# A change to a kernel

A Trainium2 kernel in raw Bass. Each change is traced through the code before it is run; then its result is given, and at the end why.

## The inputs

From the reference program:

~~~python
D_MODEL = 1024
BATCH = 1
SEQ = 1024
DEPTH = 1
MLA_HEADS = 8
MLA_NOPE = 64
MLA_ROPE = 32
MLA_V = 64
MLA_QK = MLA_NOPE + MLA_ROPE
MLA_Q_RANK = 256
MLA_KV_RANK = 128
RET_HEADS = 4
RET_DK = 64
RET_DV = 128
CHUNK = 128
Q_BLOCK = 128
D_FF = 4 * D_MODEL
ROPE_BASE = 10000.0
EPS = 1e-5
MLA_WIDTH = MLA_HEADS * MLA_V
RET_WIDTH = RET_HEADS * RET_DV
MIX_WIDTH = MLA_WIDTH + RET_WIDTH
ALPHA = (2.0 * DEPTH) ** 0.25
BETA = (8.0 * DEPTH) ** -0.25
IN_SPLITS = (MLA_Q_RANK, MLA_KV_RANK, MLA_ROPE,
             RET_HEADS * RET_DK, RET_HEADS * RET_DK, RET_WIDTH, RET_WIDTH)
IN_WIDTH = sum(IN_SPLITS)
IN_OFFSETS = tuple(int(v) for v in np.cumsum(IN_SPLITS)[:-1])
DEPTH_2 = 2
GRID_W = 64
CTX_LEN = 256
EPS_2 = 1e-6
A_WIDTH = D_MODEL // 2
A_CONV_W = 31
B_GROUPS = 4
B_WIDTH = D_MODEL // 2
B_GROUP_DIM = B_WIDTH // B_GROUPS
C_WIDTH = D_MODEL // 2
C_CONV_W = 3
HEAD_DIM = 64
N_Q_HEADS = (D_MODEL // 2) // HEAD_DIM
N_KV_HEADS = max(N_Q_HEADS // 4, 1)
WINDOW = 128
def setup_inputs(seed=0):
    out = dict(first_inputs(seed))
    for name, value in second_inputs(seed + 1).items():
        if name != "x":
            out[name + "_2"] = value
    return out
def setup_inputs(seed=0):
    import zlib
    import numpy as np
    out = dict(_drawn_inputs(seed))
    spreads = {}
    factors = {'ln_in_b': 2.671,
     'b_ada': 5.873,
     'mla_q_norm': 8.0,
     'w_uq': 7.744,
     'mla_kv_norm': 8.0,
     'ret_gn_g': 8.0,
     'ret_gn_b': 8.0,
     'ln1_b': 2.723,
     'ln2_b': 2.805,
     'ctx_2': 44.679,
     'c_ctx_2': 3.06,
     'e_norm_2': 8.0,
     'e_b_mod_2': 5.225,
     'e_a_conv_b_2': 8.0,
     'e_a_ln_g_2': 8.0,
     'e_a_ln_b_2': 8.0,
     'e_a_pw_b_2': 8.0,
     'o_norm_2': 7.707,
     'o_b_mod_2': 3.638,
     'o_sink_2': 8.0,
     'final_norm_2': 24.638}
    for name, (base, spread) in spreads.items():
        noise = np.random.default_rng([zlib.crc32(name.encode()), seed]).standard_normal(out[name].shape)
        drawn = base * np.exp(spread * noise) if base else spread * noise
        out[name] = __import__('jax').numpy.asarray(drawn.astype(out[name].dtype))
    for name, factor in factors.items():
        out[name] = (out[name] * factor).astype(out[name].dtype)
    return out
~~~

## The kernel

This version passes the check below. Parts that the changes do not touch are left out, as marked.

~~~python
from contextlib import ExitStack
import concourse.bass as bass
import numpy as np
from concourse import mybir
F32 = mybir.dt.float32
F32R = mybir.dt.float32r
BF16 = mybir.dt.bfloat16
I32 = mybir.dt.int32
ALU = mybir.AluOpType
ACT = mybir.ActivationFunctionType
AX = mybir.AxisListType
P = 128
D = 1024
KT = D // P
# ... lines 15 to 21 stand in the diff
N_Q, HEAD = 8, 64
GRID_W = 64
CONV_W = 31
PAD = CONV_W // 2
EPS_1, EPS_2 = 1e-5, 1e-6
ALPHA = 2.0 ** 0.25
IN_KR = 320
# ... lines 29 to 39 left out
VEC, _at = {}, 0
for _name, _n in VEC_PARTS:
    VEC[_name] = _at
    _at += _n
N_VEC = _at
def shape_constants():
# ... lines 46 to 93 left out
    for length in (SEQ, CTX):
        tiles = []
        for parity in range(2):
            for m in range(length // 2 // P):
                l = 2 * (m * P + np.arange(P)) + parity
                a = 2 * np.pi * (np.outer(l, np.arange(length // 2)) % length) / length
                tiles.append(np.concatenate([np.cos(a), np.sin(a)], 1))
        out[f"dft_{length}"] = np.concatenate(tiles).astype(np.float32)
    return out
def mask_constants():
    q, k = np.arange(P)[:, None], np.arange(P)[None, :]
    return np.concatenate([np.eye(P), np.where(k > q, NEG, 0.0), np.where(k < q, NEG, 0.0)], 1).astype(np.float32)
# ... lines 106 to 112 stand in the diff
        current = [0]
        def S(name):
            mine = named.setdefault(current[0], {})
            if name not in mine:
                mine[name] = banks_of_signals[current[0] % 2][len(mine)]
            return mine[name]
        def whole(name):
            return ctx.enter_context(nc.semaphore(name))
# ... lines 121 to 124 left out
        X = at("X", [P, KT, SEQ], F32, 0)
        RAW = [at(f"RAW{s}", [P, KT, P], F32, 32 * kb + 4 * kb * s) for s in range(2)]
        WH = [at(f"WH{s}", [P, KT, P], F32R, 40 * kb + 4 * kb * s) for s in range(2)]
        WL = [at(f"WL{s}", [P, KT, P], F32R, 48 * kb + 4 * kb * s) for s in range(2)]
        small = [56 * kb]
        def keep(name, shape, dt):
            n = int(np.prod(shape[1:])) * (2 if dt == BF16 else 4)
            t = at(name, shape, dt, small[0])
            small[0] += (n + 31) // 32 * 32
            return t
        IDENT = keep("IDENT", [P, P], F32)
        ONES = keep("ONES", [P, P], F32)
        MASKS = keep("MASKS", [P, 3 * P], BF16)
        V = keep("V", [P, N_VEC], F32)
        MODA = keep("MODA", [P, 48], F32)
        MODE = keep("MODE", [P, 24, 2], F32)
        MODO = keep("MODO", [P, 24, 2], F32)
        CACT = keep("CACT", [P, 8], F32)
        C2ACT = keep("C2ACT", [P, 8, 2], F32)
        GS = keep("GS", [P, 2, 8, 2], F32)
        KC = keep("KC", [P, CTX], F32)
        VC = keep("VC", [P, 2, P], F32)
        BNS = keep("BNS", [P, 8, 4, 6], F32)
# ... lines 148 to 153 stand in the diff
        def Z(name, shape, dt, offset_kb):
            return at(name, shape, dt, z0 + int(offset_kb * kb))
        HH = Z("HH", [P, KT, SEQ], F32R, 80)
        HL = Z("HL", [P, KT, SEQ], F32R, 112)
        T32 = [Z(f"T32_{s}", [P, SEQ], F32, 72 + 4 * s) for s in range(2)]
        G = [ctx.enter_context(nc.psum_tensor(f"G{s}", [P, 1024], F32)) for s in range(2)]
        M = [ctx.enter_context(nc.psum_tensor(f"M{s}", [P, 1024], F32)) for s in range(2)]
        raw_loaded = [whole(f"raw_loaded{s}") for s in range(2)]
        raw_used = [whole(f"raw_used{s}") for s in range(2)]
        w_split = [whole(f"w_split{s}") for s in range(2)]
        unit_done = [whole(f"unit_done{s}") for s in range(2)]
        unit_freed = [whole(f"unit_freed{s}") for s in range(2)]
        left = {k: whole(f"stages_left_by_{k}") for k in ("act", "pe", "dve")}
        w_high = whole("w_high")
        split_begun = whole("split_begun")
        q_half = whole("q_half")
        moved = whole("moved")
        def vec(name, i=0, n=1):
            return V[:, VEC[name] + i:VEC[name] + i + n]
        stages = []
        count = {"raw": 0, "unit": 0, "dma": 0}
        def stage(name, progs, raw=None, units=0, dmas=(), per_unit=1):
            n_raw = sum(2 * n for n, _ in raw or [])
            stages.append(dict(name=name, progs=progs, raw=raw or [], r0=count["raw"], u0=count["unit"],
                               units=units, per_unit=per_unit, dmas=list(dmas), dma_end=count["dma"] + 16 * len(dmas)))
            count["raw"] += n_raw
            count["unit"] += units
            count["dma"] += 16 * len(dmas)
        def info(name):
            return next(s for s in stages if s["name"] == name)
        def cols(w, c0):
            return lambda s, i: w[:, bass.ds(c0 + i * 256 + s * P, P)].rearrange("(k p) n -> p k n", p=P)
        def load_unit(sp, r2, s, src, view):
            need(sp, raw_used[s], r2)
            sp.dma_start(view, src).then_inc(raw_loaded[s], 16)
        def split_unit(pool, s, r2, u2):
            pool.wait_ge(raw_loaded[s], r2 * 16 + 16)
            need(pool, unit_done[s], u2)
            pool.sem_inc(split_begun, 1)
            pool.tensor_scalar(WH[s][:], RAW[s][:], 1.0, 0.0, ALU.mult, ALU.add).then_inc(w_high, 1)
            pool.wait_ge(w_high, u2 * 2 + s + 1)
            need(pool, w_split[s], u2)
            pool.tensor_tensor(WL[s][:], RAW[s][:], WH[s][:].bitcast(F32), ALU.subtract).then_inc(w_split[s], 1)
            pool.wait_ge(w_split[s], u2 + 1)
            pool.sem_inc(raw_used[s], 1)
# ... lines 199 to 201 left out
        def gemm_unit(pe, s, u2, T, acts, order=range(KT), ready=None):
            hi, lo = acts
# ... lines 204 to 216 left out
        def lead_in(name, T, signal, tiles=range(KT), freed=None):
            def first_unit(pe):
                ready = {k: (S(signal), i + 1) for i, k in enumerate(tiles)}
                if freed:
                    pe.wait_ge(S(freed[0]), freed[1])
                gemm_unit(pe, 0, info(name)["u0"] // 2, T, (HH, HL),
                          [k for k in range(KT) if k not in ready] + list(tiles), ready)
            return first_unit
        def gemm_pairs(pe, u0, n_pairs, T, acts, after=None, led=False):
# ... lines 226 to 232 left out
        def turns(eng, n, body):
            body(0)
            if n > 1:
                with eng.Fori(1, n) as i:
                    body(i)
        def need(eng, signal, value):
            if not isinstance(value, int) or value > 0:
                eng.wait_ge(signal, value)
        def unit_ready(eng, U):
            eng.wait_ge(unit_done[U % 2], U // 2 + 1)
        MP = Z("MP", [P, KT, P], F32, 72)
        MS = [Z(f"MS{s}", [P, 2, P], F32, 76 + s) for s in range(2)]
        def mod_begin(dve):
            dve.sem_inc(S("mod_rows"), 1)
            for s in range(2):
                dve.sem_inc(S(f"mod_read{s}"), 1)
# ... lines 249 to 260 left out
        def mod_sum(pe, s, n, width):
            pe.wait_ge(S(f"mod_part{s}"), n + 1)
            pe.wait_ge(S(f"mod_read{s}"), n + 1)
            for c in range(width):
                m = pe.matmul(M[s][:, c:c + 1], MS[s][:, c, :], ONES[:, 0:1], start=True, stop=True)
            m.then_inc(S(f"mod_sum{s}"), 1)
        def mod_add(dve, s, n, dst, bias):
            dve.wait_ge(S(f"mod_sum{s}"), n + 1)
            dve.tensor_scalar(dst, M[s][:, 0:dst.shape[-1]], bias, None, ALU.add).then_inc(S(f"mod_read{s}"), 1)
# ... lines 270 to 285 left out
        def h_act(act, tag, ready, T, src, scale, shift, hh=None):
            for f in range(KT):
                act.wait_ge(ready, f + 1)
                if f >= 2:
                    act.wait_ge(S(tag + "_lo"), f - 1)
                act.activation(T32[f % 2][:, :T], src(f), ACT.Identity, bias=shift(f),
                               scale=scale(f)).then_inc(S(tag + "_t32"), 1)
                act.wait_ge(S(tag + "_t32"), f + 1)
                act.activation(HH[:, f, :T], T32[f % 2][:, :T], ACT.Copy).then_inc(S(tag + "_hi"), 1)
        def h_low(dve, tag, f, T):
            dve.wait_ge(S(tag + "_hi"), f + 1)
            dve.tensor_tensor(HL[:, f, :T], T32[f % 2][:, :T], HH[:, f, :T].bitcast(F32),
                              ALU.subtract).then_inc(S(tag + "_lo"), 1)
# ... lines 299 to 338 left out
            dve.tensor_tensor(MODA[:, 0:16], G[0][:, 0:16], vec("b_ada", 0, 16), ALU.add).then_inc(S("mod_in"), 1)
# ... lines 340 to 349 left out
            dve.tensor_tensor(MODA[:, 16:24], G[1][:, 0:8], vec("b_ada", 16, 8), ALU.add).then_inc(S("mod_in"), 1)
# ... lines 351 to 661 left out
        VH = [Z(f"VH{s}", [P, NT, MLA_V], F32, 48 + 2 * s) for s in range(2)]
# ... lines 663 to 667 left out
        SCALE_M = MLA_QK ** -0.5
        causal, before = MASKS[:, P:2 * P], MASKS[:, 2 * P:3 * P]
        identb = MASKS[:, 0:P]
        PARTS = [("q", 0), ("q", 1), ("swap", 0), ("k", 0), ("swap", 1), ("k", 1), ("v", 0)]
        N_PARTS = len(PARTS)
        PART = M[1][:, 512:1024]
        MNEG, MSUM, MRDEN, MMAX = [Z(n, [P, 2, NT], F32, 95.5 + 0.0625 * j)
# ... lines 675 to 836 left out
        def turn_stage(tag, att, tile0, gate=None, tmp=None):
# ... lines 838 to 859 left out
            def act_(act):
                for j in range(4):
                    act.wait_ge(S(tag + "_out"), j + 1)
                    act.activation(HH[:, tile0 + j, :], tmp[j % 2][:], ACT.Copy).then_inc(S(tag + "_hi"), 1)
# ... lines 864 to 869 left out
        NSQ = [Z(f"NSQ{s}", [P, SEQ], F32, 4 * s) for s in range(2)]
        NR = Z("NR", [P, SEQ], F32, 8)
        def out_stage(name, w, T, X_, gate, led, squares, first_ada=None):
            along = first_ada is not None
            def gather(dve, f):
                src = [NSQ[i % 2][:, :T] if squares else X_[:, i, :T] for i in range(KT)]
                if squares:
                    dve.wait_ge(S(name + "_sq"), f + 1)
                else:
                    U = info(name)["u0"] + f
# ... lines 880 to 886 left out
            def dve_(dve):
# ... lines 888 to 901 left out
            def act_(act):
                u0 = info(name)["u0"]
                for f in range(KT if squares else 0):
                    act.wait_ge(unit_freed[(u0 + f) % 2], (u0 + f) // 2 + 1)
                    if f >= 2:
                        act.wait_ge(S(name + "_acc"), max(f - 2, 1))
                    act.activation(NSQ[f % 2][:, :T], X_[:, f, :T], ACT.Square).then_inc(S(name + "_sq"), 1)
            def pe_(pe):
                gemm_pairs(pe, info(name)["u0"], 4, T, (HH, HL), led=True,
                           after=late_sum if along else None)
                if along:
                    mod_sum(pe, 1, 3, 1)
            def sp_(sp, r0):
                with_ada(sp, r0, KT, lambda j: w[:, j * P:(j + 1) * P].rearrange("(k p) n -> p k n", p=P), first_ada)
            progs = dict(lead=lead_in(name, T, *led), pe=pe_, dve=dve_, act=act_)
            if along:
# ... lines 918 to 925 stand in the diff
            for k in range(len(tiles)):
                if ready:
                    pe.wait_ge(ready, k + 1)
                for n in range(nt):
                    m = pe.matmul(dst[:, n * w:(n + 1) * w], ONES[:], tiles[k][:, n * w:(n + 1) * w],
                                  start=(k == 0), stop=(k == len(tiles) - 1))
# ... lines 932 to 934 left out
        def norm_stage(tag, X_, T, mean, eps, finish_dve, finish_act, n_tiles=KT, sq=NSQ, r=NR, gathered=False,
                       dmas=()):
            tiles = [X_[:, f, :T] for f in range(n_tiles)]
            width = n_tiles * P
            squares = mean or not gathered
            def pe_(pe):
                if mean:
                    ones_sum(pe, M[0], T, [r] if gathered else tiles).then_inc(S(tag + "_mean"), 1)
                if squares:
                    ones_sum(pe, M[1], T, [sq[k % 2] for k in range(n_tiles)], ready=S(tag + "_sq"),
                             used=S(tag + "_squ")).then_inc(S(tag + "_var"), 1)
                else:
                    ones_sum(pe, M[1], T, [r]).then_inc(S(tag + "_var"), 1)
            def dve_(dve):
                if mean:
                    dve.wait_ge(S(tag + "_mean"), 1)
                    for f in range(n_tiles):
                        dve.scalar_tensor_tensor(out=tiles[f], in0=M[0][:, :T], scalar=-1.0 / width, in1=tiles[f],
                                                 op0=ALU.mult, op1=ALU.add).then_inc(S(tag + "_c"), 1)
                dve.wait_ge(S(tag + "_sd"), 1)
                dve.reciprocal(r[:, :T], r[:, :T]).then_inc(S(tag + "_r"), 1)
                dve.wait_ge(S(tag + "_r"), 1)
                finish_dve(dve, tag, r)
            def act_(act):
                for f in range(n_tiles if squares else 0):
                    if mean:
                        act.wait_ge(S(tag + "_c"), f + 1)
                    if f >= 2:
                        act.wait_ge(S(tag + "_squ"), f - 1)
                    act.activation(sq[f % 2][:, :T], tiles[f], ACT.Square).then_inc(S(tag + "_sq"), 1)
                act.wait_ge(S(tag + "_var"), 1)
                act.activation(r[:, :T], M[1][:, :T], ACT.Sqrt, bias=vec(eps), scale=1.0 / width)\
# ... lines 967 to 1099 stand in the diff
            def dve_(dve, tag, r):
                for f in range(KT + 1):
                    if f < KT:
                        if f >= 2:
                            dve.wait_ge(S(tag + "_t32"), f - 1)
                        dve.tensor_tensor(XN[f % 2][:], X_[:, f, :T], r[:, :T], ALU.mult).then_inc(S(tag + "_xn"), 1)
                    if f:
                        h_low(dve, tag, f - 1, T)
            def act_(act, tag):
                h_act(act, tag, S(tag + "_xn"), T, lambda f: XN[f % 2][:], lambda f: GS[:, layer, f, c:c + 1],
                      lambda f: mod[:, f, c:c + 1])
# ... lines 1111 to 1114 left out
        def even_layer(tag, X_, T, c, r_known=None):
            rms_h(tag + "n", X_, T, 0, c, gathered=False, r_known=r_known)
            w = T + 2 * PAD
            U = Z(tag + "U", [P, 4, w], F32, 0)
            GA = Z(tag + "GA", [P, 4, T], F32, 17)
            VB = Z(tag + "VB", [P, 4, T], F32, 33)
            GB = Z(tag + "GB", [P, 4, T], F32, 49)
# ... lines 1122 to 1126 left out
            def conv(dve, a, b):
                for q in range(a, b):
                    j, k = divmod(q, CONV_W)
                    src, wk = U[:, j, k:k + T], V[:, VEC["conv_w"] + j * CONV_W + k:VEC["conv_w"] + j * CONV_W + k + 1]
# ... lines 1131 to 1182 left out
            FW = Z(tag + "FW", [P, 4, P], F32, 96)
            DFTD = Z(tag + "DFTD", [P, 256], F32, 98)
# ... lines 1185 to 1288 left out
            stage(fn, dict(act=fo_act, pe=fo_pe, dve=fo_dve, sp_free=fo_sp), raw=[(n_tok // 2, None)],
                  dmas=[(FW[:], A["e_b_fw"].rearrange("g d e -> d g e")), (DFTD[:], A["dft_d"])])
            def ln_dve(dve, t_, r):
                for j in range(4):
                    dve.tensor_tensor(U[:, j, 0:T], U[:, j, 0:T], r[:, :T], ALU.mult).then_inc(S(t_ + "_xn"), 1)
            def ln_act(act, t_):
                for j in range(4):
                    act.wait_ge(S(t_ + "_xn"), j + 1)
                    act.activation(U[:, j, 0:T], U[:, j, 0:T], ACT.Silu, bias=vec("a_ln_b", j),
                                   scale=vec("a_ln_g", j)).then_inc(S(t_ + "_s"), 1)
# ... lines 1299 to 1302 left out
            def pw_pe(pe):
                r0 = info(pn)["r0"]
# ... lines 1305 to 1313 left out
            def pw_dve(dve):
                r0 = info(pn)["r0"]
                for j in range(4):
                    dve.wait_ge(raw_used[j % 2], (r0 + j) // 2 + 1)
                    dve.scalar_tensor_tensor(out=GA[:, j, :], in0=G[j % 2][:, :T], scalar=vec("pw_b", j),
                                             in1=GA[:, j, :], op0=ALU.add, op1=ALU.mult).then_inc(S(pn + "_g"), 1)
                    dve.wait_ge(S(pn + "_hi"), j + 1)
                    dve.tensor_tensor(HL[:, j, :T], GA[:, j, :], HH[:, j, :T].bitcast(F32),
                                      ALU.subtract).then_inc(S(pn + "_lo"), 1)
            def pw_act(act):
                for j in range(4):
                    act.wait_ge(S(pn + "_g"), j + 1)
                    act.activation(HH[:, j, :T], GA[:, j, :], ACT.Copy).then_inc(S(pn + "_hi"), 1)
            def pw_sp(sp, r0):
                for j in range(4):
                    load_unit(sp, (r0 + j) // 2, j % 2,
                              A["e_a_pw_w"][:, j * P:(j + 1) * P].rearrange("(k p) n -> p k n", p=P),
                              RAW[j % 2][:, 0:4, :])
            stage(pn, dict(act=pw_act, pe=pw_pe, dve=pw_dve, sp_free=pw_sp), raw=[(2, None)])
            out_stage(tag + "out", A["e_w_out"], T, X_, lambda f: MODE[:, 16 + f, c:c + 1],
                      (pn + "_lo", range(4), (pn + "_g", 3)), squares=True)
# ... lines 1335 to 1341 stand in the diff
                for f in range(2 * q, 2 * q + 2):
                    for t in range(2):
                        m = pe.transpose(M[q % 2][:, 256 * (f % 2) + t * P:256 * (f % 2) + (t + 1) * P],
                                         CT[:, t, f * P:(f + 1) * P], IDENT[:])
                m.then_inc(S("cin_tr"), 1)
        def cin_dve(dve):
# ... lines 1348 to 1351 left out
        def cin_act(act):
            act.wait_ge(S("er_sum"), 1)
            act.activation(ER[:], G[0][:], ACT.Sqrt, bias=vec("eps2"), scale=1.0 / D).then_inc(S("er_sd"), 1)
# ... lines 1355 to 1378 left out
        SX = Z("SX", [P, 4, SEQ + 2], F32, 0)
        CB = Z("CB", [P, 4, SEQ], F32, 16.25)
        OQ = Z("OQ", [P, 4, SEQ], F32, 32.25)
        OK = Z("OK", [P, SEQ], F32, 48.25)
        OV = Z("OV", [P, SEQ], F32, 52.25)
# ... lines 1384 to 1389 left out
        def odd_act(act):
            u0 = info("odd")["u0"]
            for j in range(26):
                kind = odd_units[j][0]
# ... lines 1394 to 1451 left out
        WC, WS = Z("WC", [P, SEQ], F32, 96), Z("WS", [P, SEQ], F32, 100)
        OTMP = Z("OTMP", [P, SEQ], F32, 104)
        SWAPW = Z("SWAPW", [P, P], F32, 108)
# ... lines 1455 to 1484 left out
            def low(j):
                src, hi, lo = split_parts(j)
                dve.wait_ge(S("oj_hi"), j + 1)
                dve.tensor_tensor(lo, src, hi[:].bitcast(F32), ALU.subtract).then_inc(S("oj_lo"), 1)
# ... lines 1489 to 1536 left out
        WNEG, WSUM, WSINK, WRDEN = [Z(n, [P, 2, N_Q], F32, 106 + 0.0625 * i)
# ... lines 1538 to 1540 left out
        SCALE_W = HEAD ** -0.5
# ... lines 1542 to 1762 left out
        "ln1_g": tiles(g["ln1_g"]), "ln1_b": tiles(g["ln1_b"]), "ln2_g": tiles(g["ln2_g"]),
        "ln2_b": tiles(g["ln2_b"]), "e_norm": tiles(g["e_norm_2"]), "o_norm": tiles(g["o_norm_2"]),
        "b_ada": tiles(g["b_ada"]), "e_b": tiles(g["e_b_mod_2"]),
        "o_b": tiles(g["o_b_mod_2"]), "q_norm": tiles(g["mla_q_norm"]), "kv_norm": tiles(g["mla_kv_norm"]),
# ... lines 1767 to 1795 left out
~~~

## The check

Each version is built for the chip and then run in the instruction-level simulator with its race detector on. The run must end, and the outputs must be finite and agree with the reference within bounds. A version can fail by a data race, a semaphore race, a deadlock, NaN or inf, wrong values, a read of memory that it has not written, or a refusal by the build. The simulator fills memory that was never written with NaN and refuses most reads of bytes that still belong to an earlier tile.

## Change 1, to the kernel above

~~~diff
--- before.py
+++ after.py
@@ -15,7 +15,6 @@
 SEQ = 1024
 CTX = 256
 D_FF = 4096
-N_CHUNK = D_FF // D
 MLA_HEADS, NOPE, ROPE, MLA_V = 8, 64, 32, 64
 MLA_QK = NOPE + ROPE
 RET_HEADS, RET_DK = 4, 64
@@ -106,7 +105,7 @@
 def build_program(nc, A, out):
     ctx = ExitStack()
     with ctx:
-        BANK = 40
+        BANK = 56
         banks_of_signals = [[ctx.enter_context(nc.semaphore(f"stage_signal_{b}_{i}")) for i in range(BANK)]
                             for b in range(2)]
         named = {}
@@ -148,6 +147,7 @@
         MV = keep("MV", [P, 32, 2], F32)
         SD = keep("SD", [P, 32], F32)
         RS = keep("RS", [P, 32], F32)
+        GSL, BSL = keep("GSL", [P, 8], F32), keep("BSL", [P, 8], F32)
         assert small[0] <= 64 * kb, small[0]
         z0 = small[0]
         assert base + z0 + 144 * kb <= 229368, base + z0 + 144 * kb
@@ -918,8 +918,6 @@
                 stage(name, dict(sp_free=sp_, **progs), raw=[(8, None)], units=8, per_unit=2)
             else:
                 stage(name, progs, raw=[(4, cols(w, 0))], units=8)
-        out_stage("wout", A["w_out"], SEQ, X, lambda f: MODA[:, 16 + f:17 + f],
-                  ("mturn_lo", range(4)), squares=False, first_ada=40)
         def ones_sum(pe, dst, T, tiles, ready=None, used=None):
             nt = max(1, T // 512)
             w = T // nt
@@ -967,133 +965,392 @@
                    .then_inc(S(tag + "_sd"), 1)
                 finish_act(act, tag)
             stage(tag, dict(act=act_, pe=pe_, dve=dve_), dmas=dmas)
+        def half(h):
+            return slice(512 * h, 512 * h + 512)
+        N_F = 5
+        FHT = [Z(f"FHT{i}", [P, SEQ], F32R, 4 * i) for i in range(N_F)]
+        FLT = [Z(f"FLT{i}", [P, SEQ], F32R, 20 + 4 * i) for i in range(N_F)]
+        T2 = [Z(f"T2_{s}", [P, SEQ], F32, 40 + 4 * s) for s in range(2)]
+        HSQ = [Z(f"HSQ{s}", [P, 512], F32, 48 + 2 * s) for s in range(2)]
+        HNR = [Z(f"HNR{s}", [P, 512], F32, 52 + 2 * s) for s in range(2)]
         ER = Z("ER", [P, SEQ], F32, 56)
-        def ln_finish(g, b, scale=None, shift=None):
-            def dve_(dve, tag, r):
-                for f in range(KT + 1):
-                    if f < KT:
-                        dve.scalar_tensor_tensor(out=X[:, f, :], in0=X[:, f, :], scalar=vec(g, f), in1=r[:],
-                                                 op0=ALU.mult, op1=ALU.mult).then_inc(S(tag + "_g"), 1)
-                    if f < KT and scale is not None:
-                        dve.wait_ge(S(tag + "_g"), f + 1)
-                        dve.tensor_scalar(X[:, f, :], X[:, f, :], vec(b, f), None, ALU.add).then_inc(S(tag + "_x"), 1)
-                    if f and scale is not None:
-                        h_low(dve, tag, f - 1, SEQ)
-                    if f and scale is None:
-                        dve.wait_ge(S(tag + "_xsq"), f)
-                        if f > 1:
-                            if f > 2:
-                                dve.wait_ge(S(tag + "_acc"), f - 2)
-                            dve.tensor_tensor(ER[:], NSQ[0][:] if f == 2 else ER[:], NSQ[(f - 1) % 2][:], ALU.add)\
-                               .then_inc(S(tag + "_acc"), 1)
-            def act_(act, tag):
-                if scale is not None:
-                    h_act(act, tag, S(tag + "_x"), SEQ, lambda f: X[:, f, :], scale, shift)
+        TN = [Z(f"TN{s}", [P, 512], F32, 60 + 2 * s) for s in range(2)]
+        HT = [Z(f"HT{s}", [P, 512], F32, 64 + 2 * s) for s in range(2)]
+        WMS = [Z(f"WMS{s}", [P, 2, P], F32, 68 + s) for s in range(2)]
+        RH = Z("RH", [P, 512], F32, 70)
+        CT = Z("CT", [P, 2, D], F32, 72)
+        ct_in = whole("ct_in")
+        N_C = D_FF // 512
+        LAST = N_C - 1
+        def ff_half(c):
+            return [x for n in range(2) for x in [("a", c, j, n) for j in range(4)] + [("b", c, f, n) for f in range(KT)]]
+        WF = [("o", 0, f, n) for n in range(2) for f in range(KT)] + ff_half(0)
+        for c in range(1, LAST):
+            WF += [("a", c, j, 2) for j in range(0 if c == 1 else 1, 4)]
+            if c + 1 < LAST:
+                WF.append(("a", c + 1, 0, 2))
+            WF += [("b", c, f, 2) for f in range(KT)]
+        WF += ff_half(LAST)
+        WF_AT = {u: i for i, u in enumerate(WF)}
+        A_AT = {u: i for i, u in enumerate([u for u in WF if u[0] == "a"])}
+        wf_mods = [("w_ada", "b_ada", MODA, 40 + j) for j in range(8)] + \
+            [("e_w_mod", "e_b", MODE, j) for j in range(24)] + [("o_w_mod", "o_b", MODO, j) for j in range(24)]
+        mod_behind, wf_loads, unit_load, mod_load = {}, [], {}, {}
+        for i, (kind, c, f, n) in enumerate(WF):
+            unit_load[i] = len(wf_loads)
+            wf_loads.append(("w", i))
+            if (kind == "o" and n == 0) or (n == 2 and (kind == "a" or f % 2)):
+                q = len(mod_load)
+                mod_behind[i], mod_load[q] = q, len(wf_loads)
+                wf_loads.append(("m", q))
+        assert len(mod_load) == len(wf_mods) and len(wf_loads) % 2 == 0 and len(WF) % 2 == 0
+        def wf_cols(n):
+            return slice(0, SEQ) if n == 2 else half(n)
+        def wf_U(i):
+            return info("wf")["u0"] + i
+        def wf_sp(sp, r0):
+            for what, i in wf_loads:
+                r = r0 + (unit_load if what == "w" else mod_load)[i]
+                if what == "m":
+                    w, _, _, j = wf_mods[i]
+                    src = A[w][:, j * P:(j + 1) * P]
+                    dst = RAW[r % 2][:]
+                else:
+                    kind, c, f, n = WF[i]
+                    src = {"o": lambda: A["w_out"][:, f * P:(f + 1) * P],
+                           "a": lambda: A["w_ff1"][:, c * 512 + f * P:c * 512 + (f + 1) * P],
+                           "b": lambda: A["w_ff2"][c * 512:(c + 1) * 512, f * P:(f + 1) * P]}[kind]()
+                    dst = RAW[r % 2][:, 0:4 if kind == "b" else 8, :]
+                load_unit(sp, r // 2, r % 2, src.rearrange("(k p) n -> p k n", p=P), dst)
+        def wf_pool(pool):
+            r0 = info("wf")["r0"]
+            for i, (kind, c, f, n) in enumerate(WF):
+                r, U = r0 + unit_load[i], wf_U(i)
+                k = 4 if kind == "b" else 8
+                raw, hi, lo = RAW[r % 2][:, 0:k, :], WH[U % 2][:, 0:k, :], WL[U % 2][:, 0:k, :]
+                pool.wait_ge(raw_loaded[r % 2], (r // 2) * 16 + 16)
+                need(pool, unit_done[U % 2], U // 2)
+                pool.tensor_scalar(hi, raw, 1.0, 0.0, ALU.mult, ALU.add).then_inc(w_high, 1)
+                pool.wait_ge(w_high, U + 1)
+                need(pool, w_split[U % 2], U // 2)
+                pool.tensor_tensor(lo, raw, hi.bitcast(F32), ALU.subtract).then_inc(w_split[U % 2], 1)
+                pool.wait_ge(w_split[U % 2], U // 2 + 1)
+                pool.sem_inc(raw_used[r % 2], 1)
+        def wf_unit(pe, i):
+            kind, c, f, n = WF[i]
+            U, s = wf_U(i), wf_U(i) % 2
+            pe.wait_ge(w_split[s], U // 2 + 1)
+            need(pe, unit_freed[s], U // 2)
+            order = list(range(4 if kind == "b" else KT))
+            if i == 0:
+                order = order[4:] + order[:4]
+            if kind == "a" and c == 0 and f == 0:
+                pe.wait_ge(S("l1_lo"), KT * (n + 1))
+            for j, k in enumerate(order):
+                if i == 0 and k < 4:
+                    pe.wait_ge(S("mturn_lo"), k + 1)
+                if kind == "b":
+                    pe.wait_ge(S("ff_lo"), A_AT["a", c, k, n] + 1)
+                    hi, lo = FHT[(4 * c + k) % N_F], FLT[(4 * c + k) % N_F]
+                else:
+                    hi, lo = HH[:, k, :], HL[:, k, :]
+                for part, moving in ((WH, hi), (WH, lo), (WL, hi)):
+                    for h in ((0, 1) if n == 2 else (n,)):
+                        m = pe.matmul(G[s][:, half(h)], part[s][:, k, :], moving[:, half(h)],
+                                      start=(j == 0 and part is WH and moving is hi),
+                                      stop=(j == len(order) - 1 and part is WL))
+            m.then_inc(unit_done[s], 1)
+        def wf_lead(pe):
+            wf_unit(pe, 0)
+        def norm_mean_pe(pe, tag, h):
+            pe.wait_ge(S(tag + "_acc"), 7 * h + 7)
+            pe.matmul(M[0][:, half(h)], ONES[:], HNR[h][:], start=True, stop=True).then_inc(S(tag + "_mean"), 1)
+        def norm_var_pe(pe, tag, h):
+            for f in range(KT):
+                pe.wait_ge(S(tag + "_sq"), KT * h + f + 1)
+                pe.matmul(M[1][:, half(h)], ONES[:], HSQ[f % 2][:], start=(f == 0), stop=(f == KT - 1))\
+                  .then_inc(S(tag + "_squ"), 1)
+        MOD_COL = 1020
+        def wf_mod_sum(pe, q):
+            width = 1 if q < 8 else 2
+            pe.wait_ge(S("mod_part"), q + 1)
+            if q >= 2:
+                pe.wait_ge(S("mod_read"), q - 1)
+            for x in range(width):
+                m = pe.matmul(M[q % 2][:, MOD_COL + x:MOD_COL + x + 1], WMS[q % 2][:, x, :], ONES[:, 0:1],
+                              start=True, stop=True)
+            m.then_inc(S("mod_sum"), 1)
+        def wf_pe(pe):
+            after = {("o", 0, 0, 1): lambda: norm_mean_pe(pe, "l1", 0), ("o", 0, 2, 1): lambda: norm_var_pe(pe, "l1", 0),
+                     ("a", 0, 0, 0): lambda: norm_mean_pe(pe, "l1", 1), ("a", 0, 2, 0): lambda: norm_var_pe(pe, "l1", 1),
+                     ("a", LAST, 0, 1): lambda: norm_mean_pe(pe, "l2", 0),
+                     ("a", LAST, 2, 1): lambda: norm_var_pe(pe, "l2", 0)}
+            for i, u in enumerate(WF):
+                if i:
+                    wf_unit(pe, i)
+                if i in mod_behind:
+                    wf_mod_sum(pe, mod_behind[i])
+                if u in after:
+                    after[u]()
+            norm_mean_pe(pe, "l2", 1)
+            norm_var_pe(pe, "l2", 1)
+        def wf_act(act):
+            for t in range(2):
+                act.dma_start(CT[:, t, :], A["ctx"][t * P:(t + 1) * P, :]).then_inc(ct_in, 16)
+            def squares(tag, h):
+                for f in range(KT):
+                    g = KT * h + f
+                    act.wait_ge(S(tag + "_c"), g + 1)
+                    if g >= 2:
+                        act.wait_ge(S(tag + "_squ"), g - 1)
+                    act.activation(HSQ[f % 2][:], X[:, f, half(h)], ACT.Square).then_inc(S(tag + "_sq"), 1)
+            def root(tag, h):
+                act.wait_ge(S(tag + "_squ"), KT * h + KT)
+                if h:
+                    act.wait_ge(S(tag + "_xn"), KT)
+                act.activation(RH[:], M[1][:, half(h)], ACT.Sqrt, bias=vec("eps1"), scale=1.0 / D)\
+                   .then_inc(S(tag + "_sd"), 1)
+            def first_finish(h):
+                act.wait_ge(S("l1_gs"), 3)
+                for f in range(KT):
+                    g = KT * h + f
+                    act.wait_ge(S("l1_xn"), g + 1)
+                    if g >= 2:
+                        act.wait_ge(S("l1_lo"), g - 1)
+                    act.activation(HT[f % 2][:], TN[f % 2][:], ACT.Identity, bias=BSL[:, f:f + 1], scale=GSL[:, f:f + 1])\
+                       .then_inc(S("l1_t32"), 1)
+                    act.wait_ge(S("l1_t32"), g + 1)
+                    act.activation(HH[:, f, half(h)], HT[f % 2][:], ACT.Copy).then_inc(S("l1_hi"), 1)
+                    act.activation(X[:, f, half(h)], TN[f % 2][:], ACT.Identity, bias=vec("ln1_b", f),
+                                   scale=vec("ln1_g", f)).then_inc(S("l1_x"), 1)
+            def second_finish(h):
+                for f in range(KT):
+                    g = KT * h + f
+                    act.wait_ge(S("l2_xn"), g + 1)
+                    act.activation(X[:, f, half(h)], TN[f % 2][:], ACT.Identity, bias=vec("ln2_b", f),
+                                   scale=vec("ln2_g", f)).then_inc(S("l2_x"), 1)
+                    act.wait_ge(S("l2_x"), g + 1)
+                    if f >= 2:
+                        act.wait_ge(S("l2_er"), 7 * h + max(f - 2, 1))
+                    elif h:
+                        act.wait_ge(S("l2_er"), 6 + f)
+                    act.activation(HT[f % 2][:], X[:, f, half(h)], ACT.Square).then_inc(S("l2_xsq"), 1)
+            def feed(u):
+                i, a = WF_AT[u], A_AT[u]
+                _, c, j, n = u
+                U, s, t, cc = wf_U(i), wf_U(i) % 2, T2[a % 2], wf_cols(n)
+                unit_ready(act, U)
+                if a >= 2:
+                    act.wait_ge(S("ff_lo"), a - 1)
+                act.activation(t[:, cc], G[s][:, cc], ACT.Relu).then_inc(unit_freed[s], 1)
+                act.wait_ge(unit_freed[s], U // 2 + 1)
+                act.activation(t[:, cc], t[:, cc], ACT.Square).then_inc(S("ff_sq"), 1)
+                act.wait_ge(S("ff_sq"), a + 1)
+                act.activation(FHT[(4 * c + j) % N_F][:, cc], t[:, cc], ACT.Copy).then_inc(S("ff_hi"), 1)
+            squares("l1", 0)
+            root("l1", 0)
+            first_finish(0)
+            feed(("a", 0, 0, 0))
+            squares("l1", 1)
+            feed(("a", 0, 1, 0))
+            feed(("a", 0, 2, 0))
+            root("l1", 1)
+            feed(("a", 0, 3, 0))
+            first_finish(1)
+            for u in A_AT:
+                if u[1] in range(1, LAST) or u[1] == 0 and u[3] == 1 or u[1] == LAST and u[3] == 0:
+                    feed(u)
+            feed(("a", LAST, 0, 1))
+            squares("l2", 0)
+            for j in range(1, 4):
+                feed(("a", LAST, j, 1))
+            root("l2", 0)
+            second_finish(0)
+            squares("l2", 1)
+            root("l2", 1)
+            second_finish(1)
+        def wf_dve(dve):
+            rows_done = [0]
+            def mod_rows_of(q):
+                r = info("wf")["r0"] + mod_load[q]
+                xs = [CACT[:]] if q < 8 else [C2ACT[:, :, 0], C2ACT[:, :, 1]]
+                dve.wait_ge(raw_loaded[r % 2], (r // 2) * 16 + 16)
+                if q >= 2:
+                    dve.wait_ge(S("mod_sum"), q - 1)
+                for k in range(KT):
+                    for x, v in enumerate(xs):
+                        acc = WMS[q % 2][:, x, :]
+                        if k == 0:
+                            dve.tensor_scalar(acc, RAW[r % 2][:, 0, :], v[:, 0:1], None, ALU.mult)\
+                               .then_inc(S("mod_row"), 1)
+                        else:
+                            dve.wait_ge(S("mod_row"), rows_done[0] + 1 - len(xs))
+                            dve.scalar_tensor_tensor(out=acc, in0=RAW[r % 2][:, k, :], scalar=v[:, k:k + 1], in1=acc,
+                                                     op0=ALU.mult, op1=ALU.add).then_inc(S("mod_row"), 1)
+                        rows_done[0] += 1
+                dve.wait_ge(S("mod_row"), rows_done[0])
+                dve.sem_inc(raw_used[r % 2], 1)
+                dve.sem_inc(S("mod_part"), 1)
+            def mod_add_of(q):
+                _, bias, dst, j = wf_mods[q]
+                dve.wait_ge(S("mod_sum"), q + 1)
+                if q < 8:
+                    dve.tensor_scalar(dst[:, j:j + 1], M[q % 2][:, MOD_COL:MOD_COL + 1], vec(bias, j), None, ALU.add)\
+                       .then_inc(S("mod_read"), 1)
+                else:
+                    dve.tensor_scalar(dst[:, j, :], M[q % 2][:, MOD_COL:MOD_COL + 2], vec(bias, j), None, ALU.add)\
+                       .then_inc(S("mod_read"), 1)
+            def freed(u):
+                U = wf_U(WF_AT[u])
+                dve.wait_ge(unit_freed[U % 2], U // 2 + 1)
+            def evict(u, gate, behind=None):
+                _, c, f, n = u
+                U, cc = wf_U(WF_AT[u]), wf_cols(n)
+                unit_ready(dve, U)
+                if behind:
+                    freed(behind)
+                if u[0] == "b" and c == 0:
+                    dve.wait_ge(S("l1_x"), KT * n + f + 1)
+                if u[0] == "b":
+                    dve.wait_ge(S("mod_read"), 8)
+                dve.scalar_tensor_tensor(out=X[:, f, cc], in0=G[U % 2][:, cc], scalar=gate, in1=X[:, f, cc],
+                                         op0=ALU.mult, op1=ALU.add).then_inc(unit_freed[U % 2], 1)
+            def evict_out(f, n):
+                evict(("o", 0, f, n), MODA[:, 16 + f:17 + f])
+            b_units = [u for u in WF if u[0] == "b"]
+            def evict_ff(u):
+                k = b_units.index(u)
+                evict(u, MODA[:, 40 + u[2]:41 + u[2]], b_units[k - 1] if k else None)
+            def feed_low(u):
+                _, c, j, n = u
+                a, cc, k = A_AT[u], wf_cols(n), (4 * c + j) % N_F
+                dve.wait_ge(S("ff_hi"), a + 1)
+                dve.tensor_tensor(FLT[k][:, cc], T2[a % 2][:, cc], FHT[k][:, cc].bitcast(F32), ALU.subtract)\
+                   .then_inc(S("ff_lo"), 1)
+            def gather(tag, last, f, h):
+                if f == 0:
                     return
+                freed(last(f, h))
+                if f > 1:
+                    dve.wait_ge(S(tag + "_acc"), 7 * h + f - 1)
+                dve.tensor_tensor(HNR[h][:], X[:, 0, half(h)] if f == 1 else HNR[h][:], X[:, f, half(h)], ALU.add)\
+                   .then_inc(S(tag + "_acc"), 1)
+            def gather_out(f, h):
+                gather("l1", lambda f, h: ("o", 0, f, h), f, h)
+            def gather_ff(f, h):
+                gather("l2", lambda f, h: ("b", LAST, f, h), f, h)
+            def center(tag, h):
+                dve.wait_ge(S(tag + "_mean"), h + 1)
                 for f in range(KT):
-                    act.wait_ge(S(tag + "_g"), f + 1)
-                    act.activation(X[:, f, :], X[:, f, :], ACT.Identity, bias=vec(b, f), scale=1.0)\
-                       .then_inc(S(tag + "_x"), 1)
-                    act.wait_ge(S(tag + "_x"), f + 1)
-                    if f >= 2:
-                        act.wait_ge(S(tag + "_acc"), max(f - 2, 1))
-                    act.activation(NSQ[f % 2][:], X[:, f, :], ACT.Square).then_inc(S(tag + "_xsq"), 1)
-            return dve_, act_
-        norm_stage("ln1", X, SEQ, True, "eps1", *ln_finish("ln1_g", "ln1_b", lambda f: MODA[:, 32 + f:33 + f],
-                                                           lambda f: MODA[:, 24 + f:25 + f]), gathered=True)
-        FH = Z("FH", [P, KT, SEQ], F32R, 0)
-        FL = Z("FL", [P, KT, SEQ], F32R, 32)
-        T2 = [Z(f"T2_{s}", [P, SEQ], F32, 64 + 4 * s) for s in range(2)]
-        PER_CHUNK = 3 * KT // N_CHUNK
-        def ff_mod(q):
-            if q >= 2 * PER_CHUNK:
-                return None
-            return (("e_w_mod", "e_b", MODE) if q < PER_CHUNK else ("o_w_mod", "o_b", MODO)) + (q % PER_CHUNK,)
-        def ff_r2(c, q):
-            return c * (8 + PER_CHUNK) + (info("ff")["r0"] // 2 + min(q // 2, PER_CHUNK) + q // 2)
-        def ff_mod_rows(dve, c, q):
-            if ff_mod(q):
-                mod_rows(dve, q % 2, ff_r2(c, q) + 1, c * (4 * PER_CHUNK) + 2 * q, [C2ACT[:, :, 0], C2ACT[:, :, 1]])
-        def ff_mod_sum(pe, c, q):
-            if ff_mod(q):
-                mod_sum(pe, q % 2, c * PER_CHUNK + q // 2, 2)
-        def ff_mod_add(dve, c, q):
-            if ff_mod(q):
-                _, bias, dst, j = ff_mod(q)
-                mod_add(dve, q % 2, c * PER_CHUNK + q // 2,
-                        dst[:, bass.ds(c * PER_CHUNK + j, 1), :].rearrange("p a b -> p (a b)"),
-                        V[:, bass.ds(c * PER_CHUNK + (VEC[bias] + j), 1)])
-        def ff_pool(pool):
-            u0 = info("ff")["u0"]
-            def chunk(c):
-                for q in range(2 * KT):
-                    split_unit(pool, q % 2, ff_r2(c, q), c * 8 + (u0 // 2 + q // 2))
-            turns(pool, N_CHUNK, chunk)
-        def ff_pe(pe):
-            u0 = info("ff")["u0"]
-            def chunk(c):
-                for q in range(2 * KT):
-                    ready = {k: (S("ff_lo"), c * 8 + (k + 2)) for k in range(KT)} if q == KT else None
-                    if q or not isinstance(c, int):
-                        gemm_unit(pe, q % 2, c * 8 + (u0 // 2 + q // 2), SEQ, (FH, FL) if q >= KT else (HH, HL),
-                                  ready=ready)
-                    if q:
-                        ff_mod_sum(pe, c, q - 1)
-            turns(pe, N_CHUNK, chunk)
-        def ff_act(act):
-            u0 = info("ff")["u0"]
-            with act.Fori(0, N_CHUNK) as c:
-                for j in range(KT):
-                    s = j % 2
-                    act.wait_ge(unit_done[s], c * 8 + (u0 // 2 + j // 2 + 1))
-                    act.wait_ge(S("ff_lo"), c * 8 + (max(j - 1, 0) + 1))
-                    act.activation(T2[s][:], G[s][:], ACT.Relu).then_inc(unit_freed[s], 1)
-                    act.wait_ge(unit_freed[s], c * 8 + (u0 // 2 + j // 2 + 1))
-                    act.activation(T2[s][:], T2[s][:], ACT.Square).then_inc(S("ff_sq"), 1)
-                    act.wait_ge(S("ff_sq"), c * 8 + (j + 1))
-                    act.activation(FH[:, j, :], T2[s][:], ACT.Copy).then_inc(S("ff_hi"), 1)
-        def ff_dve(dve):
-            u0 = info("ff")["u0"]
-            dve.sem_inc(S("ff_lo"), 1)
-            mod_begin(dve)
-            with dve.Fori(0, N_CHUNK) as c:
-                for j in range(KT):
-                    ff_mod_rows(dve, c, j)
-                    dve.wait_ge(S("ff_hi"), c * 8 + (j + 1))
-                    dve.tensor_tensor(FL[:, j, :], T2[j % 2][:], FH[:, j, :].bitcast(F32),
-                                      ALU.subtract).then_inc(S("ff_lo"), 1)
-                    if j:
-                        ff_mod_add(dve, c, j - 1)
-                for f in range(KT):
-                    s = f % 2
-                    ff_mod_rows(dve, c, KT + f)
-                    dve.wait_ge(unit_done[s], c * 8 + (u0 // 2 + 4 + f // 2 + 1))
-                    dve.wait_ge(unit_freed[s], c * 8 + (u0 // 2 + 4 + f // 2))
-                    dve.scalar_tensor_tensor(out=X[:, f, :], in0=G[s][:], scalar=MODA[:, 40 + f:41 + f],
-                                             in1=X[:, f, :], op0=ALU.mult, op1=ALU.add).then_inc(unit_freed[s], 1)
-                    ff_mod_add(dve, c, KT + f - 1)
-            for s in range(2):
-                dve.wait_ge(S(f"mod_read{s}"), N_CHUNK * PER_CHUNK + 1)
+                    dve.scalar_tensor_tensor(out=X[:, f, half(h)], in0=M[0][:, half(h)], scalar=-1.0 / D,
+                                             in1=X[:, f, half(h)], op0=ALU.mult, op1=ALU.add).then_inc(S(tag + "_c"), 1)
+            def inverse(tag, h):
+                dve.wait_ge(S(tag + "_sd"), h + 1)
+                dve.reciprocal(RH[:], RH[:]).then_inc(S(tag + "_r"), 1)
+                dve.wait_ge(S(tag + "_r"), h + 1)
+            def scaled(tag, f, h):
+                g = KT * h + f
+                if g >= 2:
+                    dve.wait_ge(S(tag + "_x"), g - 1)
+                dve.wait_ge(S(tag + "_c"), g + 1)
+                dve.tensor_tensor(TN[f % 2][:], X[:, f, half(h)], RH[:], ALU.mult).then_inc(S(tag + "_xn"), 1)
+            def low(f, h):
+                dve.wait_ge(S("l1_hi"), KT * h + f + 1)
+                dve.tensor_tensor(HL[:, f, half(h)], HT[f % 2][:], HH[:, f, half(h)].bitcast(F32), ALU.subtract)\
+                   .then_inc(S("l1_lo"), 1)
+            def rms_add(f, h):
+                if f == 0:
+                    return
+                dve.wait_ge(S("l2_xsq"), KT * h + f + 1)
+                if f > 1:
+                    dve.wait_ge(S("l2_er"), 7 * h + f - 1)
+                dve.tensor_tensor(ER[:, half(h)], HT[0][:] if f == 1 else ER[:, half(h)], HT[f % 2][:], ALU.add)\
+                   .then_inc(S("l2_er"), 1)
+            dve.tensor_tensor(GSL[:], vec("ln1_g", 0, 8), MODA[:, 32:40], ALU.mult).then_inc(S("l1_gs"), 1)
+            dve.tensor_tensor(BSL[:], vec("ln1_b", 0, 8), MODA[:, 32:40], ALU.mult).then_inc(S("l1_gs"), 1)
+            dve.wait_ge(S("l1_gs"), 2)
+            dve.tensor_tensor(BSL[:], BSL[:], MODA[:, 24:32], ALU.add).then_inc(S("l1_gs"), 1)
+            for f in range(KT):
+                mod_rows_of(f)
+                evict_out(f, 0)
+                if f:
+                    mod_add_of(f - 1)
+                    gather_out(f - 1, 0)
+            gather_out(KT - 1, 0)
+            mod_add_of(7)
+            evict_out(0, 1)
+            center("l1", 0)
+            for f in (1, 2):
+                evict_out(f, 1)
+                gather_out(f, 1)
+            inverse("l1", 0)
+            scaled("l1", 0, 0)
+            for f in range(1, KT):
+                scaled("l1", f, 0)
+                low(f - 1, 0)
+                if f in (1, 3, 5, 7):
+                    evict_out(3 + f // 2, 1)
+                    gather_out(3 + f // 2, 1)
+            low(KT - 1, 0)
+            evict_out(7, 1)
+            gather_out(7, 1)
+            feed_low(("a", 0, 0, 0))
+            center("l1", 1)
+            for j in (1, 2):
+                feed_low(("a", 0, j, 0))
+            inverse("l1", 1)
+            feed_low(("a", 0, 3, 0))
+            scaled("l1", 0, 1)
+            for f in range(1, KT):
+                scaled("l1", f, 1)
+                low(f - 1, 1)
+                evict_ff(("b", 0, f - 1, 0))
+            low(KT - 1, 1)
+            evict_ff(("b", 0, KT - 1, 0))
+            next_q = [8]
+            for i in range(WF_AT["a", 0, 0, 1], len(WF)):
+                u = WF[i]
+                if u == ("a", LAST, 0, 1):
+                    break
+                if next_q[0] in mod_load and i + 1 in mod_behind and mod_behind[i + 1] == next_q[0]:
+                    if next_q[0] > 8:
+                        mod_add_of(next_q[0] - 1)
+                    mod_rows_of(next_q[0])
+                    next_q[0] += 1
+                feed_low(u) if u[0] == "a" else evict_ff(u)
+                if u == ("b", LAST - 1, KT - 1, 2):
+                    mod_add_of(next_q[0] - 1)
+                if u[0] == "b" and u[1] == LAST and u[2] >= 1:
+                    gather_ff(u[2] - 1, 0)
+            gather_ff(KT - 1, 0)
+            feed_low(("a", LAST, 0, 1))
+            center("l2", 0)
+            for j in range(1, 4):
+                feed_low(("a", LAST, j, 1))
+            inverse("l2", 0)
+            scaled("l2", 0, 0)
+            for f in range(1, KT):
+                scaled("l2", f, 0)
+                rms_add(f - 1, 0)
+                evict_ff(("b", LAST, f - 1, 1))
+                gather_ff(f - 1, 1)
+            rms_add(KT - 1, 0)
+            evict_ff(("b", LAST, KT - 1, 1))
+            gather_ff(KT - 1, 1)
+            center("l2", 1)
+            dve.wait_ge(S("mod_read"), len(wf_mods))
             for l, (mod, gain) in enumerate(((MODE, "e_norm"), (MODO, "o_norm"))):
                 for c in range(2):
                     dve.scalar_tensor_tensor(out=GS[:, l, :, c], in0=mod[:, 8:16, c], scalar=1.0,
                                              in1=vec(gain, 0, 8), op0=ALU.add, op1=ALU.mult).then_inc(S("gs"), 1)
-        def ff_sp(sp, r0):
-            with sp.Fori(0, N_CHUNK) as c:
-                for q in range(2 * KT):
-                    s, f = q % 2, q % KT
-                    src = A["w_ff1"][:, bass.ds(c * D + f * P, P)] if q < KT else \
-                        A["w_ff2"][bass.ds(c * D, D), f * P:(f + 1) * P]
-                    load_unit(sp, ff_r2(c, q), s, src.rearrange("(k p) n -> p k n", p=P), RAW[s][:])
-                    if ff_mod(q):
-                        w, _, _, j = ff_mod(q)
-                        load_unit(sp, ff_r2(c, q) + 1, s, A[w][:, bass.ds(c * (PER_CHUNK * P) + j * P, P)]
-                                  .rearrange("(k p) n -> p k n", p=P), RAW[s][:])
-        stage("ff", dict(lead=lead_in("ff", SEQ, "ln1_lo"), act=ff_act, pe=ff_pe, dve=ff_dve, sp_free=ff_sp, pool=ff_pool),
-              raw=[((8 + PER_CHUNK) * N_CHUNK, None)], units=16 * N_CHUNK)
-        CT = Z("CT", [P, 2, D], F32, 44)
-        norm_stage("ln2", X, SEQ, True, "eps1", *ln_finish("ln2_g", "ln2_b"),
-                   dmas=[(CT[:, t, :], A["ctx"][t * P:(t + 1) * P, :]) for t in range(2)])
+            inverse("l2", 1)
+            scaled("l2", 0, 1)
+            for f in range(1, KT):
+                scaled("l2", f, 1)
+                rms_add(f - 1, 1)
+            rms_add(KT - 1, 1)
+        stage("wf", dict(lead=wf_lead, act=wf_act, pe=wf_pe, dve=wf_dve, sp_free=wf_sp, pool=wf_pool),
+              raw=[(len(wf_loads) // 2, None)], units=len(WF))
         def rms_h(tag, X_, T, layer, c, gathered=True, r_known=None):
             mod = (MODE, MODO)[layer]
             XN = [Z(f"XN{tag}{s}", [P, T], F32, 12 + 4 * s) for s in range(2)]
@@ -1335,7 +1592,7 @@
         XC = Z("XC", [P, KT, CTX], F32, 22)
         def cin_pe(pe):
             ones_sum(pe, G[0], SEQ, [ER]).then_inc(S("er_sum"), 1)
-            pe.wait_ge(moved, info("ln2")["dma_end"])
+            pe.wait_ge(ct_in, 32)
             for q in range(4):
                 if q >= 2:
                     pe.wait_ge(S("cin_x"), q - 1)
~~~

### Trace

**Step 1. The diff, hunk by hunk.**
- `N_CHUNK` goes. `BANK` goes from 40 to 56, so 112 stage semaphores.
- `GSL`, `BSL`: two [P,8] F32 tiles after `RS`.
- `out_stage("wout", ...)` goes.
- `ln_finish`, stages ln1, ff and ln2 go. One stage "wf" takes their place; the o units, chunk 0, the last chunk and both norms run on column halves 0:512 and 512:1024.
- New Z tiles in KiB: FHT 0-20, FLT 20-40, T2 40-48, HSQ 48-52, HNR 52-56, ER 56-60, TN 60-64, HT 64-68, WMS 68-70, RH 70-72, CT 72-80.
- PSUM: G[0] and G[1] for units, M[0] for means, M[1] for variances, columns 1020 and 1021 of both for modulation sums.
- `cin_pe` waits on `ct_in` 32 instead of `moved`.

**Step 2. Space.** HH starts at 80 and CT ends there, so no new Z tiles overlap. The kept tiles without V sum to 5920 bytes; GSL and BSL add 64, and 8192 are allowed. V would have to exceed 552 columns to break `assert small[0] <= 64 * kb`. `VEC_PARTS` is left out, so the exact total cannot be formed, but growth is only 64 bytes. Distinct wf signals come to about 32, below 56.

**Step 3. Counts.** WF has 16 (o) + 24 + 6·12 + 24 = 136 units. Modulation loads: 8 behind o at n=0, 24 behind a at n=2, 24 behind odd b at n=2, so 56 = 8+24+24. Loads total 192, even. The assert holds.

**Step 4. RAW slots.** Can load r+2 overwrite a slot in use? `load_unit` needs `raw_used[s]` at r//2. Pool gives it for "w" after WL completes, DVE for "m" after `mod_row` reaches `rows_done[0]`. Load r+2 cannot exist before load r is released, so the two incrementing engines cannot substitute for each other. Pool's `w_high` target U+1 equals the old `u2 * 2 + s + 1`.

**Step 5. The lead.** `wf_unit(pe, 0)` reads k=4..7 first, then k=0..3 behind `mturn_lo` k+1, as the removed `lead_in` did. It uses no wf-stage name through S.

**Step 6. o units and modulation.** For f=3, DVE runs `mod_rows_of(3)` (waits `mod_sum` 2), `evict_out(3,0)`, `mod_add_of(2)`. PE after unit 3 needs `mod_part` 4 and `mod_read` 2; both precede. For two vectors, the wait `rows_done + 1 - 2` names exactly the previous k of the same x.

**Step 7. First norm, possible cycle?** PE after ("o",0,0,1) waits `l1_acc` 7; DVE has reached `gather_out(7,0)` without that unit. PE units 9 and 10 follow; 10 needs unit 8 freed, which `evict_out(0,1)` does before `center`. Variance after unit 10 feeds `l1_squ`, so squares at g>=2 advance. Then unit 16 waits `l1_lo` 8, and unit 14 was freed at f=7 of the DVE loop. No cycle.

**Step 8. HH overwritten while o reads it?** `first_finish(0)` writes HH half 0; the remaining o units read half 1 through `moving[:, half(h)]`. `first_finish(1)` follows `l1_xn` 9, which follows `gather_out(7,1)`, hence every o unit. Ordered.

**Step 9. Second half.** DVE: `feed_low` a0, `center(1)`, `feed_low` 1 and 2, `inverse`, `feed_low` 3. ACT: feed 0, squares, feeds 1 and 2, root, feed 3. Feed 2 needs `ff_lo` 1, feed 3 needs 2. PE's variance after unit 18 needs unit 16 freed, done by feed 0. The orders interlock without a loop. RH is rewritten after `l1_xn` 8.

**Step 10. The ring of five.** Chunk 1 uses slots 4,0,1,2 and ("a",2,0) slot 3: free. ("a",2,1) takes slot 4, read by b of chunk 1. ACT writes it only after that a unit is done, and PE issues it after b(1,7); the Trainium skill's page on TensorE says matmuls start and complete in program order. Last chunk: slots 3,4,0,1 against chunk 6's 4,0,1,2; none is early, since `c + 1 < LAST` fails at c = 6. T2 is guarded by `ff_lo` a-1.

**Step 11. Middle modulations.** q=8 sits behind unit 40; DVE makes its rows at i=39 before evicting 39. Its load follows w40 and needs w39 split, which needs unit 37 done: already so. At i=40, `mod_add_of(8)` needs unit 40, which needs unit 38 freed. At a b with f=7, the add for its own sum needs that unit, whose requirement is b5 freed. The final q=55 is added after ("b",6,7,2).

**Step 12. Columns 1020 and 1021 against the norms.** Mean and variance of half 1 overwrite that bank. In l1, `l1_acc` 14 follows `mod_add_of(7)`; q=8 rows follow `center("l1",1)` and q=9 rows follow `inverse`, which waited for ACT's read of M[1]. In l2, acc 14 follows `mod_add_of(55)`. Each sum carries start=True and is one matmul, so the PSUM page's rule that a start clears the bank's written-bits of the quadrants it covers hurts no open group. Consecutive q alternate M, and q waits for the add of q-2.

**Step 13. X.** b at c=0 waits `l1_x` 8n+f+1, so ACT's affine write lands first. Later b units wait for the previous b. The gate waits `mod_read` 8.

**Step 14. Second norm.** HT for f=2 or 3 needs `l2_er` 7h+1; f=7 needs 7h+5; h=1 with f=0 or 1 needs 6 or 7. They match the reads in `rms_add`, which adds HT[0] and HT[1] at f=1. TN waits `l2_x` g-1. Each h makes 7 additions, matching 7h+f-1. DVE evicts b(7,f-1,1) between scaled tiles; PE needs nothing later from DVE for those units.

**Step 15. Values.** GSL = g·m and BSL = b·m + shift, so TN·GSL+BSL equals the old scale(TN·g+b)+shift. X = TN·g+b as before. ff residual and gate keep their formula. The old evict inside `out_stage` is left out, so its equality with the new one cannot be read.

**Step 16. CT.** Two DMAs to `ct_in`, waited at the full 32. Bytes 72-80 were T32. ACT issues the DMAs inside wf; the stage entry wait on other engines is left out, as `left` shows only by name. Stages cin and later keep their order.

**Step 17. `split_begun`.** `wf_pool` no longer increments it, while `split_unit` did for every unit. Would a later absolute wait hang? No waiter is printed, so nothing shown makes it fail; it stays an open risk.

**Step 18. Weighing.** No printed line yields a cycle, an unordered access or a changed value. The riskiest new access is the ring slot reuse in FHT, closed by `unit_ready(act, U)` on a unit issued after the readers. The remaining doubts are unseen waiters on `split_begun` and the stage entry. The forecast is a pass.

Verdict before the run: it passes the check (chance of passing: 77 in 100).

### Result

The version passed the check. It also gave the right result on a Trainium2 chip.

## Why change 1 passed

A near version read memory that it had not written, or went out of bounds:

~~~text
RuntimeError: Attempt to read data for sbuf tensor BSL_171 (id: 128) accessed memory that's potentially conflicting with
  - FHT0_145 (line 123, 
~~~

From that version to this one:

~~~diff
--- before.py
+++ after.py
@@ -148,4 +148,5 @@
         SD = keep("SD", [P, 32], F32)
         RS = keep("RS", [P, 32], F32)
+        GSL, BSL = keep("GSL", [P, 8], F32), keep("BSL", [P, 8], F32)
         assert small[0] <= 64 * kb, small[0]
         z0 = small[0]
@@ -1084,5 +1085,5 @@
                      ("a", 0, 0, 0): lambda: norm_mean_pe(pe, "l1", 1), ("a", 0, 2, 0): lambda: norm_var_pe(pe, "l1", 1),
                      ("a", LAST, 0, 1): lambda: norm_mean_pe(pe, "l2", 0),
-                     ("a", LAST, 3, 1): lambda: norm_var_pe(pe, "l2", 0)}
+                     ("a", LAST, 2, 1): lambda: norm_var_pe(pe, "l2", 0)}
             for i, u in enumerate(WF):
                 if i:
@@ -1094,5 +1095,4 @@
             norm_mean_pe(pe, "l2", 1)
             norm_var_pe(pe, "l2", 1)
-        GSL, BSL = keep("GSL", [P, 8], F32), keep("BSL", [P, 8], F32)
         def wf_act(act):
             for t in range(2):
~~~

The break nearest to this change is where `GSL` and `BSL` are made. `keep` hands out bytes at `small[0]`, and `z0 = small[0]` fixes the base of every `Z` tile. Here both tiles are kept before that line, so they lie below `z0`.

In the near version they are kept after it: `GSL` takes z0+0 to z0+31 and `BSL` z0+32 to z0+63, inside `FHT0`, which `Z` puts at z0+0 to z0+4095. The message names that pair: a read of `BSL` conflicts with `FHT0`. `assert small[0] <= 64 * kb` has already run by then. On a chip `feed(("a", 0, 0, 0))` writes `FHT0` before `first_finish(1)` reads both tiles, so those values would be lost (not run on a chip).

The second differing line matters too. ACT runs `squares("l2", 0)` before feeding `("a", LAST, 1, 1)`, and from f=2 it waits on `l2_squ`. With the variance behind `("a", LAST, 3, 1)`, PE would first need the unit of j=1 freed, which ACT does only after those squares: a cycle (not run; the message shows only the overlap). Behind `("a", LAST, 2, 1)` PE needs only j=0 freed, which `feed(("a", LAST, 0, 1))` has done.

The rules come from the code (`keep`, `z0`, the waits) and the overlap from the message.

The trace in hindsight. The forecast was right. Steps 2 and 7 to 14 carried it, but step 2 closed space by totals and by `CT` ending where `HH` starts; it never asked whether `GSL` and `BSL` are kept before `z0 = small[0]`. Step 9 walked the interlock of ACT, PE and DVE for l1; step 14 did not repeat it for l2, where the near version's cycle lies.

False: step 12, "Each sum carries start=True and is one matmul". From q=8 on, `width` is 2, so a sum is two matmuls into columns 1020 and 1021; each column is complete after one, so nothing is lost.

Steps 15 to 17 rested partly on left-out lines. The pass settles the stage entry for `CT` and the missing `split_begun` increments for the simulator, and the chip result was right too.

To carry over. When a change adds tiles from a running allocator whose position was copied as the base of another region, check that each new allocation stands before the copy. When a norm is interleaved with matmul units, walk each placement of its variance sum against the unit that must be freed first, for every norm and not only the first.
